# A change to a kernel

A Trainium2 kernel in Tile for eight cores. Each change is traced through the code before it is run; then its result is given, and at the end why.

## The inputs

From the reference program:

~~~python
D_MODEL = 1024
BATCH = 1
SEQ = 256
DEPTH = 2
PLE_DIM = 256
D_FF = 2752
M_HEADS = 4
M_HEAD_DIM = 256
M_WIDTH = M_HEADS * M_HEAD_DIM
M_CHUNK = 64
CONV_K = 4
A_Q_HEADS = 16
A_KV_HEADS = 4
A_HEAD_DIM = 64
A_GROUP = A_Q_HEADS // A_KV_HEADS
A_WIDTH = A_Q_HEADS * A_HEAD_DIM
A_KV_WIDTH = A_KV_HEADS * A_HEAD_DIM
WINDOW = 128
A_BLOCK = 128
EPS = 1e-6
N_IN = 4 * M_WIDTH + 2 * M_HEADS + A_WIDTH + 2 * A_KV_WIDTH + 2 * D_MODEL
kernel_name = "hybrid_mlstm_swa_macaron_ple"
_drawn_inputs = setup_float32
def setup_float32(seed: int = 0) -> dict:
    key = jax.random.key(0)
    ks = jax.random.split(key, 32)
    def w(k, fan_in, fan_out, scale=1.0):
        return jax.random.normal(k, (DEPTH, fan_in, fan_out), jnp.float32) * (scale * fan_in ** -0.5)
    def gain(k, n):
        return 1.0 + 0.05 * jax.random.normal(k, (DEPTH, n), jnp.float32)
    f_bias = jnp.linspace(3.0, 6.0, M_HEADS, dtype=jnp.float32)[None, :] + 0.1 * jax.random.normal(ks[10], (DEPTH, M_HEADS), jnp.float32)
    return {
        "x": jax.random.normal(ks[0], (BATCH, SEQ, D_MODEL), jnp.float32),
        "p": jax.random.normal(ks[1], (DEPTH, BATCH, SEQ, PLE_DIM), jnp.float32),
        "ffn1_norm": gain(ks[2], D_MODEL),
        "ffn1_w_gate": w(ks[3], D_MODEL, D_FF),
        "ffn1_w_up": w(ks[4], D_MODEL, D_FF),
        "ffn1_w_down": w(ks[5], D_FF, D_MODEL, 0.5),
        "mix_norm": gain(ks[6], D_MODEL),
        "w_in": w(ks[7], D_MODEL, N_IN),
        "m_conv_w": jax.random.normal(ks[8], (DEPTH, CONV_K, 2 * M_WIDTH), jnp.float32) * (CONV_K ** -0.5),
        "m_conv_b": 0.02 * jax.random.normal(ks[9], (DEPTH, 2 * M_WIDTH), jnp.float32),
        "m_igate_b": 0.1 * jax.random.normal(ks[11], (DEPTH, M_HEADS), jnp.float32),
        "m_fgate_b": f_bias,
        "m_out_norm": gain(ks[12], M_WIDTH),
        "a_q_norm": gain(ks[13], A_HEAD_DIM),
        "a_k_norm": gain(ks[14], A_HEAD_DIM),
        "a_sinks": 0.5 * jax.random.normal(ks[15], (DEPTH, A_Q_HEADS), jnp.float32),
        "w_branch_m": w(ks[16], M_WIDTH, D_MODEL),
        "w_branch_a": w(ks[17], A_WIDTH, D_MODEL),
        "w_out": w(ks[18], D_MODEL, D_MODEL, 0.5),
        "ffn2_norm": gain(ks[19], D_MODEL),
        "ffn2_w_gate": w(ks[20], D_MODEL, D_FF),
        "ffn2_w_up": w(ks[21], D_MODEL, D_FF),
        "ffn2_w_down": w(ks[22], D_FF, D_MODEL, 0.5),
        "ple_norm": gain(ks[23], D_MODEL),
        "ple_gate_w": w(ks[24], D_MODEL, D_MODEL),
        "ple_proj_w": w(ks[25], PLE_DIM, D_MODEL, 0.5),
    }
def setup_float32(seed=0):
    import zlib
    import numpy as np
    out = dict(_drawn_inputs(seed))
    spreads = {}
    factors = {'ffn1_norm': 3.786,
     'mix_norm': 3.174,
     'm_conv_b': 46.192,
     'm_igate_b': 200.0,
     'm_out_norm': 5.676,
     'a_q_norm': 8.0,
     'a_k_norm': 8.0,
     'a_sinks': 56.852,
     'ffn2_norm': 4.157,
     'ple_norm': 37.663}
    for name, (base, spread) in spreads.items():
        noise = np.random.default_rng([zlib.crc32(name.encode()), seed]).standard_normal(out[name].shape)
        drawn = base * np.exp(spread * noise) if base else spread * noise
        out[name] = __import__('jax').numpy.asarray(drawn.astype(out[name].dtype))
    for name, factor in factors.items():
        out[name] = (out[name] * factor).astype(out[name].dtype)
    return out
def setup_inputs():
    return {k: jnp.asarray(v).astype(jnp.bfloat16) for k, v in setup_float32(0).items()}
~~~

## The kernel

This version passes the check below. Parts that the changes do not touch are left out, as marked.

~~~python
import math
import concourse.bass as bass
from concourse import mybir
BF = mybir.dt.bfloat16
HF = mybir.dt.float16
F32 = mybir.dt.float32
AF = mybir.ActivationFunctionType
ALU = mybir.AluOpType
AX = mybir.AxisListType
GROUP = [list(range(8))]
ALL = ("core_a", "core_b", "hbm")
PAIR = ("core_a", "core_b")
P = 128
T = 256
KC = 8
EPS = 1e-6
HALF = (slice(0, 128), slice(128, 256))
def input_shard_spec():
    return {
        "ffn1_w_gate": (None, None, ALL),
        "ffn1_w_up": (None, None, ALL),
        "ffn1_w_down": (None, ALL, None),
# ... lines 23 to 38 left out
def kernel(tc, ins, outs):
    nc = tc.nc
    pid = nc.sync.partition_id()
    head = nc.sync.snap(pid // 2)
    with (
        tc.sbuf_pool(name="const", bufs=1) as cp,
        tc.sbuf_pool(name="wts", bufs=1) as wp,
        tc.sbuf_pool(name="exch", bufs=1) as xp,
        tc.sbuf_pool(name="work", bufs=2) as kp,
        tc.psum_pool(name="ps", bufs=1) as pp,
    ):
        Kernel(tc, nc, ins, outs, pid, head, cp, wp, xp, kp, pp).run()
class Kernel:
    def __init__(self, tc, nc, ins, outs, pid, head, cp, wp, xp, kp, pp):
        self.tc, self.nc, self.ins, self.outs = tc, nc, ins, outs
        self.pid, self.head = pid, head
        self.cp, self.wp, self.xp, self.kp, self.pp = cp, wp, xp, kp, pp
    def const(self, name, shape, dt):
        return self.cp.tile(shape, dt, name=name, tag=name)
    def work(self, name, shape, dt, bufs=2):
        if name in ("it", "ft", "ab", "lf", "nm"):
            return self.kp.tile(shape, dt, name=name, tag="rowf", bufs=3)
        if name in ("am", "d2", "hm", "ma", "mm", "tp", "pls", "t1", "gz"):
            return self.kp.tile(shape, dt, name=name, tag="f32", bufs=4)
        if name in ("hb", "ho"):
            return self.kp.tile(shape, dt, name=name, tag={"hb": "hg", "ho": "sq"}[name], bufs=2)
        if name in ("aqk", "ar", "tg", "asq", "qn", "act", "hmb", "ha", "mg", "e2"):
            bufs = 1
        return self.kp.tile(shape, dt, name=name, tag=name, bufs=bufs)
    def psA(self, name, dt=F32, shape=None):
        return self.pp.tile(shape or [P, 512], dt, name=name, tag="A", bufs=4)
    def psB(self, name, dt=F32, shape=None):
        return self.pp.tile(shape or [P, 512], dt, name=name, tag="B", bufs=3)
    def psS(self, name, dt=F32, shape=None):
        return self.pp.tile(shape or [P, 512], dt, name=name, tag="S", bufs=1)
    def run(self):
        nc, tc = self.nc, self.tc
        self.h = self.const("hres", [P, T], F32)
        self.last = None
        self.load_x()
        self.plan()
        self.need("f1", 0)
        self.need("mixif", 0)
        self.need("mixaqk", 0)
        self.small_params()
        self.consts()
        self.pend = []
        self.sem_i = self.hi = self.ai = 0
        self.shared = {}
        with tc.collective(replica_groups=GROUP, shared_outs=self.exchange_tiles(), sems=54) as cc:
            self.cc = cc
            eng = mybir.EngineType
            guard = tc.manual_schedule(engines={eng.PE, eng.Activation, eng.DVE, eng.Pool})
            guard.__enter__()
            self.first_input()
            self.masks()
            for L in range(2):
                self.ffn(L, "f1", 2 + L)
                self.mix(L, 4 + L)
                self.ffn(L, "f2", 6 + L)
                self.ple(L, 1 if L == 0 else None)
            guard.__exit__(None, None, None)
    def table(self, name):
        self.nc.scalar.preload_act_table_set({"silu": "silu_and_others", "ln": "natural_log_exp_and_others"}[name])
    def mm(self, *a, **k):
        self.last = self.nc.tensor.matmul(*a, **k)
        return self.last
    def warm(self, n):
        if n <= 0:
            return
        pw = self.psS("wm")
        for _ in range(n):
            self.nc.tensor.matmul(pw[:], self.wz[:, 0:P], self.wz[:], start=True, stop=True)
    def emit(self, gate):
        key, cost, fn = self.queue.pop(0)
        d = fn()
        if gate is not None:
            self.tc.add_manual_dep(d.ins, gate.ins.name, mybir.DependencyInfo(mybir.DependencyClass.Sync, mybir.DependencyReason.DATA), reason="weight load pacing")
        return cost
    def pump(self, us):
        self.credit = min(self.credit + us, 2.0)
        while self.queue and self.credit > 0.5 * self.queue[0][1]:
            self.credit -= self.emit(self.last)
    def need(self, nm, L):
        while any(q[0] == (nm, L) for q in self.queue):
            self.emit(self.last)
        return self.W[{"mix": "mix", "pps": "ple"}.get(nm[:3], nm), L]
    def plan(self):
        nc, ins = self.nc, self.ins
        pid, head = self.pid, self.head
        self.W, self.queue, self.credit = {}, [], 0.0
        W = self.W
        def lazy(key, name, shape, bufs=2):
            def get():
                d = W.setdefault(key, {})
                if name not in d:
                    d[name] = self.wtile(name, shape, bufs)
                return d[name]
            return get
        def add(key, cost, out, src):
            self.queue.append((key, cost, lambda: nc.sync.dma_start(out=out(), in_=src())))
        def ffn(L, nm, key):
            key = (key, L)
            wg, wu, wd = lazy(key, "wg", [P, KC, 344]), lazy(key, "wu", [P, KC, 344]), lazy(key, "wd", [P, 3, 1024])
            for t, n in ((wg, "_w_gate"), (wu, "_w_up")):
                for k in (0, 4):
                    add(key, 1.0, lambda t=t, k=k: t()[:, k : k + 4, :], lambda n=n, k=k: ins[nm + n][L].rearrange("(k p) f -> p k f", p=P)[:, k : k + 4, :])
            d = ins[nm + "_w_down"]
            for m in range(2):
                add(key, 0.75, lambda m=m: wd()[:, m, :], lambda m=m: d[L, m * P : (m + 1) * P, :])
            add(key, 0.5, lambda: wd()[0:88, 2, :], lambda: d[L, 256:344, :])
# ... lines 150 to 152 left out
            def sub(n):
                return ("mix" + n, L)
            def sl(s, t, c0, off, n, cost, ks=(0, 8)):
                add(sub(s), cost, lambda: t()[:, ks[0] : ks[1], c0 : c0 + n], lambda: win[L, :, bass.ds(off, n)].rearrange("(k p) f -> p k f", p=P)[:, ks[0] : ks[1], :])
# ... lines 157 to 177 left out
        def ple(L):
            key = ("ple", L)
            wg, wp, pn = lazy(key, "wpg", [P, KC, P]), lazy(key, "wpp", [P, 2, P]), lazy(key, "pn", [P, 2, T])
            kp = ("pps", L)
            add(kp, 0.4, lambda: pn()[:], lambda: ins["p"][L, 0].rearrange("(a p) f -> p a f", p=P))
            add(kp, 0.4, lambda: wp()[:], lambda: ins["ple_proj_w"][L].rearrange("(k p) f -> p k f", p=P))
            return lambda: add(key, 1.4, lambda: wg()[:], lambda: ins["ple_gate_w"][L].rearrange("(k p) f -> p k f", p=P))
        for L in range(2):
# ... lines 186 to 190 left out
    def share(self, L, name, shape, dt, init=None, bufs=1):
        key = (L, name)
        if key not in self.shared:
            t = self.work(name, shape, dt, bufs=bufs)
            if init is not None:
                init(t)
            self.shared[key] = t
        return self.shared[key]
    def consts(self):
# ... lines 200 to 203 left out
        self.ident = self.const("ident", [P, P], BF)
        nc.gpsimd.memset(self.ident[:], 1.0)
        nc.gpsimd.affine_select(self.ident[:], self.ident[:], pattern=[[-1, P]], compare_op=ALU.is_equal, fill=0.0, base=0, channel_multiplier=1)
        nc.vector.tensor_copy(self.identf[:], self.ident[:])
        self.identh = self.const("identh", [P, P], HF)
        nc.vector.tensor_copy(self.identh[:], self.ident[:])
        self.ones = self.const("ones", [P, P], BF)
        nc.vector.memset(self.ones[:], 1.0)
        self.inv_d = self.const("inv_d", [8, 1], BF)
        nc.vector.memset(self.inv_d[:], 1.0 / 1024)
# ... lines 214 to 228 left out
        nc.vector.memset(self.lneps[:], math.log(EPS))
        self.onerow = self.const("onerow", [1, T], F32)
        nc.vector.memset(self.onerow[:], 1.0)
        self.mone = self.const("mone", [1, P], F32)
        nc.vector.memset(self.mone[:], -1.0)
        self.onerowb = self.const("onerowb", [1, P], BF)
        nc.vector.memset(self.onerowb[:], 1.0)
    def masks(self):
        nc = self.nc
        self.maskT = self.const("maskT", [P, 1, P], F32)
        nc.gpsimd.memset(self.maskT[:], 0.0)
        nc.gpsimd.affine_select(self.maskT[:], self.maskT[:], pattern=[[0, 1], [1, P]], compare_op=ALU.is_ge, fill=-1e30, base=0, channel_multiplier=-1)
        self.maskA = self.const("maskA", [P, 2, 2, P], F32)
        nc.gpsimd.memset(self.maskA[:], 0.0)
        nc.gpsimd.affine_select(self.maskA[:, :, 0, :], self.maskA[:, :, 0, :], pattern=[[0, 2], [1, P]], compare_op=ALU.is_gt, fill=-1e30, base=0, channel_multiplier=-1)
        nc.gpsimd.affine_select(self.maskA[:, :, 1, :], self.maskA[:, :, 1, :], pattern=[[0, 2], [-1, P]], compare_op=ALU.is_ge, fill=-1e30, base=0, channel_multiplier=1)
    def exchange_tiles(self):
        xp = self.xp
        n = 3
        self.hT = [xp.tile([P, KC, T], HF, name=f"hT{i}", tag=f"hT{i}") for i in range(n)]
        self.st = [xp.tile([8, T], BF, name=f"st{i}", tag=f"st{i}") for i in range(n)]
        self.a2a = [xp.tile([P, KC, T], HF, name=f"a2a{i}", tag=f"a2a{i}") for i in range(2)]
        self.hmG = xp.tile([P, KC, T], HF, name="hmG", tag="hmG")
        self.haG = xp.tile([P, KC, T], HF, name="haG", tag="haG")
        self.mgG = xp.tile([P, KC, T], HF, name="mgG", tag="mgG")
        self.outG = xp.tile([P, 2, KC, P], BF, name="outG", tag="outG")
        return [t[:] for t in [*self.hT, *self.st, *self.a2a, self.hmG, self.haG, self.mgG, self.outG]]
    def sem(self):
        s = self.cc.sems[self.sem_i]
        self.sem_i += 1
        return s
    def gather(self, dst, src, pat="R p f -> S p R f", **kw):
        s = self.sem()
        kw = kw or {"repeat": pat}
        inc = self.cc.remote_dma_broadcast_einops(dst, src, remote_sem=s, **kw)
        self.cc.wait_inc(s, inc, acquire=[dst])
    def load_x(self):
        nc = self.nc
        x = self.ins["x"]
        self.xa = self.kp.tile([P, 2, 1024], BF, name="xa", tag="dn", bufs=1)
        for a in range(2):
            nc.sync.dma_start(out=self.xa[:, a, :], in_=x[0, a * P : (a + 1) * P, :])
        self.xo = self.const("xo", [P, 2, P], BF)
        self.prow = self.const("prow", [10, P], BF)
        self.frow = self.const("frow", [8, P], BF)
        ins = self.ins
        nc.scalar.dma_start(out=self.frow[:], in_=ins["ffn1_norm"][0].rearrange("(k p) -> k p", p=P))
        self.crow = self.const("crow", [10, 512], BF)
    def small_params(self):
        nc, ins = self.nc, self.ins
        nc.sync.dma_start(out=self.prow[0:2, :], in_=ins["ffn1_norm"][:, bass.ds(self.pid * P, P)])
        nc.sync.dma_start(out=self.xo[:], in_=ins["x"][0, :, bass.ds(self.pid * P, P)].rearrange("(a p) f -> p a f", p=P))
        for o in range(2):
            nc.sync.dma_start(out=self.crow[0:8, o * 256 : (o + 1) * 256], in_=ins["m_conv_w"][:, :, bass.ds(self.head * 256 + o * 1024, 256)].rearrange("l j c -> (l j) c"))
            nc.sync.dma_start(out=self.crow[8:10, o * 256 : (o + 1) * 256], in_=ins["m_conv_b"][:, bass.ds(self.head * 256 + o * 1024, 256)])
    def first_input(self):
# ... lines 285 to 292 left out
        junk = self.kp.tile([P, 1024], BF, name="junk", tag="sc", bufs=2)
# ... lines 294 to 305 left out
    def param_loads(self):
        nc, ins = self.nc, self.ins
        for i, n in enumerate(("mix_norm", "ffn2_norm", "ple_norm", "m_out_norm")):
            nc.scalar.dma_start(out=self.prow[2 + 2 * i : 4 + 2 * i, :], in_=ins[n][:, :])
        self.arow = self.const("arow", [4, P], BF)
        for i, n in enumerate(("a_q_norm", "a_k_norm")):
            nc.scalar.dma_start(out=self.arow[2 * i : 2 * i + 2, 0:64], in_=ins[n][:, :])
        self.sinkb = self.const("sink_b", [P, 4], BF)
        nc.scalar.dma_start(out=self.sinkb[:], in_=ins["a_sinks"][:, :].flatten()[None, :].to_broadcast([P, 4]))
        self.gbb = self.const("gb_b", [1, 4], BF)
        nc.scalar.dma_start(out=self.gbb[:, 0:2], in_=ins["m_igate_b"][:, :].rearrange("l o -> o l"))
        nc.scalar.dma_start(out=self.gbb[:, 2:4], in_=ins["m_fgate_b"][:, :].rearrange("l o -> o l"))
    def conv_params(self):
# ... lines 319 to 321 left out
        pw = self.psS("pgp", BF, [P, 16])
        nc.tensor.transpose(pw[:, 0:10], self.prow[:], self.ident[0:10, 0:10])
        nc.tensor.transpose(pw[:, 10:14], self.arow[:], self.ident[0:4, 0:4])
        nc.vector.tensor_copy(self.gp[:], pw[:, 0:10])
        self.ga = self.const("ga", [P, 4], F32)
        nc.vector.tensor_copy(self.ga[:], pw[:, 10:14])
        self.gph = self.const("gph", [P, 8], F32)
        nc.vector.tensor_scalar(self.gph[:], self.gp[:, 0:8], 0.5, None, ALU.mult)
        self.g_mo = self.const("g_mo", [P, 2], F32)
        nc.vector.tensor_scalar(self.g_mo[:], self.gp[:, 8:10], 0.5, None, ALU.mult)
        self.g_aqm = self.const("g_aqm", [P, 2, 2], F32)
        nc.vector.memset(self.g_aqm[:], 0.0)
        for e in range(2):
            es = slice(e * 64, (e + 1) * 64)
            nc.vector.tensor_copy(self.g_aqm[es, :, e], self.ga[es, 0:2])
        self.g_ak = self.ga[:, 2:4]
        self.sink = self.const("sink", [P, 4], F32)
        nc.vector.tensor_copy(self.sink[:], self.sinkb[:])
        self.gb = self.const("gb", [1, 4], F32)
        nc.vector.tensor_copy(self.gb[:], self.gbb[:])
        self.cwp = self.const("cwp", [P, 4, 10], F32)
        pc = self.psS("pcw", BF, [P, 4, 16])
        for i in range(4):
            nc.tensor.transpose(pc[:, i, 0:10], self.crow[:, i * P : (i + 1) * P], self.ident[0:10, 0:10])
        nc.vector.tensor_copy(self.cwp[:], pc[:, :, 0:10])
        pt = self.psS("pt", BF, [P, T])
        for a in range(2):
            nc.tensor.transpose(pt[:, a * P : (a + 1) * P], self.xo[:, a, :], self.ident[:])
        nc.vector.tensor_copy(self.h[:], pt[:])
    def conv_diag(self, L):
        nc = self.nc
        dg = self.wp.tile([P, 4, 4, P], BF, name="dg", tag="dg", bufs=1)
        for i in range(4):
            for j in range(4):
                nc.vector.tensor_scalar(dg[:, i, j, :], self.ident[:], self.cwp[:, i, 4 * L + j : 4 * L + j + 1], None, ALU.mult)
        return dg
    def wtile(self, name, shape, bufs):
        return self.wp.tile(shape, BF, name=name, tag=name, bufs=bufs)
    def pre_h(self, gi):
        if gi is None:
            return None
        hgp = self.work("hgp", [P, T], F32, bufs=1)
        self.nc.vector.tensor_scalar(hgp[:], self.h[:], self.gp[:, gi : gi + 1], None, ALU.mult)
        return hgp
    def send_h(self, x, src, hgp, gi):
        nc = self.nc
        ts = HALF[x]
        i = self.hi % 3
        hg = self.work("hg", [P, P], HF)
        nc.vector.scalar_tensor_tensor(hg[:], src, self.gph[:, gi : gi + 1], hgp[:, ts], ALU.mult, ALU.add)
        self.gather(self.hT[i][:, :, ts], hg[:])
        nc.vector.scalar_tensor_tensor(self.h[:, ts], src, 0.5, self.h[:, ts], ALU.mult, ALU.add)
        sq = self.work("sq", [P, P], BF)
        nc.scalar.activation(sq[:], self.h[:, ts], AF.Square)
        self.hi += x
        return sq
    def send_st(self, x, sq):
        nc = self.nc
        ts = HALF[x]
        i = (self.hi - x) % 3
        ps = self.psS("pst", F32, [1, P])
        nc.tensor.matmul(ps[:], self.ones[:, 0:1], sq[:], start=True, stop=True)
        row = self.work("row", [1, P], BF)
        nc.scalar.activation(row[:], ps[:], AF.Copy)
        self.gather(self.st[i][:, ts], row[:], pat="R p f -> S (R p) f")
    def defer(self, x, sq):
        self.pend.append((x, sq))
    def flush(self):
        for x, sq in self.pend:
            self.send_st(x, sq)
        self.pend = []
    def recv(self):
        i = (self.hi - 1) % 3
        return self.hT[i], self.st[i]
    def rstd_col(self, x, st):
        nc = self.nc
        rcol = self.work("rcol", [P, 1], F32, bufs=4)
        vc = self.work("vc", [P, 1], F32)
        if st is None:
            nc.vector.tensor_scalar(vc[:], self.xms[:, x : x + 1], EPS, None, ALU.add)
        else:
            ps = self.psS("pcol", F32, [P, 1])
            self.mm(ps[:], st[:, HALF[x]], self.inv_d[:], start=True, stop=True)
            nc.vector.tensor_scalar(vc[:], ps[:], EPS, None, ALU.add)
        nc.gpsimd.tensor_tensor(rcol[:], vc[:], self.nhalf[:, 0:1], ALU.pow)
        return rcol
    def rstd_row(self, x, rcol, R):
        pr = self.psS("pr", F32, [P, P])
        self.mm(pr[:], rcol[:].to_broadcast([P, P]), self.identf[:], start=True, stop=True)
        self.nc.scalar.activation(R[:, HALF[x]], pr[:], AF.Copy)
    def ffn(self, L, nm, gnext):
        nc = self.nc
        w = self.need(nm, L)
        wg, wu, wd = w["wg"], w["wu"], w["wd"]
        if (nm, L) == ("f1", 0):
            hT, st = self.xT, None
        else:
            hT, st = self.recv()
        a2a = self.a2a[self.ai % 2]
        self.ai += 1
        act = self.work("act", [P, 3, T], HF)
        R = self.work("R", [P, T], F32, 1)
        def pgu(x, m, pg, slot, mid=None):
            mw = 128 if m < 2 else 88
            for u, wt in enumerate((wg, wu)):
                for k in range(KC):
                    self.mm(pg[0:mw, slot, u, :], wt[:, k, m * P : m * P + mw], hT[:, k, HALF[x]], start=(k == 0), stop=(k == 7))
                    if k == 0 and u == 0 and (x == 0 or (nm, L) != ("f1", 0)):
                        self.pump(1.35)
                self.flush()
        def evict(x, m0, n, mw, pg):
            ts = HALF[x]
            rb = R[0:mw, ts][:, None, :].to_broadcast([mw, n, P])
            t1 = self.work("t1", [P, 2, P], F32)
            nc.vector.tensor_tensor(t1[0:mw, 0:n, :], pg[0:mw, 0:n, 0, :], rb, ALU.mult)
            sg = self.work("sg", [P, 2, P], HF)
            nc.scalar.activation(sg[0:mw, 0:n, :], t1[0:mw, 0:n, :], AF.Silu)
            t2 = self.work("t2", [P, 2, P], HF)
            nc.vector.tensor_tensor(t2[0:mw, 0:n, :], pg[0:mw, 0:n, 1, :], rb, ALU.mult)
            nc.vector.tensor_tensor(act[0:mw, m0 : m0 + n, ts], sg[0:mw, 0:n, :], t2[0:mw, 0:n, :], ALU.mult)
        for x in range(2):
            pg = self.psB("pgu", F32, [P, 2, 2, P])
            pgu(x, 0, pg, 0)
            rcol = self.rstd_col(x, st)
            pgu(x, 1, pg, 1)
            self.rstd_row(x, rcol, R)
            evict(x, 0, 2, P, pg)
            pg = self.psB("pgu", F32, [P, 2, 2, P])
            pgu(x, 2, pg, 0)
            evict(x, 2, 1, 88, pg)
        dn = self.work("dn", [P, 2, KC, P], HF, 1)
        for x in range(2):
            ts = HALF[x]
            pd = [self.psA(f"pd{i}", F32, [P, 4, P]) for i in range(2)]
            for m in range(3):
                mw = 128 if m < 2 else 88
                for c in range(KC):
                    self.mm(pd[c // 4][:, c % 4, :], wd[0:mw, m, c * P : (c + 1) * P], act[0:mw, m, ts], start=(m == 0 and c % 4 == 0), stop=(m == 2), skip_group_check=True)
            nc.vector.tensor_copy(dn[:, x, 0:4, :], pd[0][:])
            nc.scalar.activation(dn[:, x, 4:8, :], pd[1][:], AF.Copy)
            self.gather(a2a[:, :, ts], dn[:, x], rearrange="R p S f -> S p R f")
        if (nm, L) == ("f1", 0):
            self.conv_params()
        hgp = self.pre_h(gnext)
        if nm == "f1":
            self.table("ln")
            self.prep_mix(L)
        self.warm(2)
        self.hop("po", lambda x, k: (self.ident[:], a2a[:, k, HALF[x]]), hgp, gnext)
    def hop(self, name, operands, hgp, gnext):
        sq = None
        for x in range(2):
            po = self.psB(name, F32, [P, P])
            for k in range(KC):
                lhs, rhs = operands(x, k)
                self.mm(po[:], lhs, rhs, start=(k == 0), stop=(k == 7))
            sq = self.send_h(x, po[:], hgp, gnext)
            if x == 0:
                self.warm(3)
                self.send_st(0, sq)
        self.defer(1, sq)
    def prep_mix(self, L):
        nc = self.nc
        self.need("mixif", L)
        w = self.need("mixaqk", L)
        w["if"] = self.wtile("wif", [P, KC, 33], 2)
        head = nc.gpsimd.snap(nc.gpsimd.partition_id() // 2)
        nc.gpsimd.memset(w["if"][:], 0.0)
        for i in range(2):
            nc.gpsimd.tensor_copy(w["if"][:, :, 32 * i : 32 * i + 1], w["wifr"][:, :, bass.ds(head + 4 * i, 1)])
        nc.gpsimd.tensor_copy(w["waqk"][:, :, 192:256], w["waqk"][:, :, 128:192])
    def mix(self, L, gnext):
        nc = self.nc
        hT, st = self.recv()
        w = self.need("mixaqk", L)
        Ls = slice(L, L + 1)
        W = lambda n, s, d, b=2: self.work(n, s, d, bufs=b)
# ... lines 499 to 502 left out
        kn = W("kn", [P, T], HF, 1)
        rB = W("rB", [1, T], F32, 1)
        rC = W("rC", [1, T], F32, 1)
        rG = W("rG", [1, T], F32, 1)
        cc = W("ccol", [P, 2], F32, 1)
        dg = self.conv_diag(L)
        hgp = self.pre_h(gnext)
        paq = self.psB("paq", F32, [P, 2, T])
        for x in range(2):
            for i in range(2):
                for k in range(KC):
                    self.mm(paq[:, i, HALF[x]], w["waqk"][:, k, i * P : (i + 1) * P], hT[:, k, HALF[x]], start=(k == 0), stop=(k == 7))
                    if k == 0:
                        self.pump(0.8)
                self.flush()
        asq = W("asq", [P, 2, T], BF)
        nc.scalar.activation(asq[:], paq[:], AF.Square)
        pR = self.psS("pR", F32, [P, T])
        self.mm(pR[:], self.inv8[:], st[:], start=True, stop=True)
        R = W("R", [P, T], F32, 1)
        nc.scalar.activation(R[:], pR[:], AF.Ln, bias=self.epsc[:])
        nc.scalar.activation(R[:], R[:], AF.Exp, scale=-0.5)
        pif = self.psB("pif", F32, [33, T])
        for k in range(KC):
            self.mm(pif[:], w["if"][:, k, :], hT[:, k, :], start=(k == 0), stop=(k == 7))
            if k == 0:
                self.pump(1.0)
        ift = W("ift", [33, T], F32, 1)
        nc.vector.tensor_tensor(ift[:], pif[:], R[0:33], ALU.mult)
        ft = W("ft", [1, T], F32)
        nc.vector.tensor_scalar(ft[:], ift[32:33, :], self.gb[:, 2 + L : 3 + L], None, ALU.add)
        pss = self.psA("pss", F32, [P, 2, T])
        for i in range(2):
            self.mm(pss[:, i, :], self.eps8[:], st[:], start=(i == 0), stop=False, skip_group_check=True)
        for i in range(2):
            self.mm(pss[:, i, :], self.blk[:], asq[:, i, :], start=False, stop=True, skip_group_check=True)
        pcol = self.psS("pcol", F32, [P, 2])
        for a in range(2):
            self.mm(pcol[:, a : a + 1], st[:, HALF[a]], self.inv_d[:], start=True, stop=True)
        ar = W("ar", [P, 2, T], F32)
        nc.scalar.activation(ar[:], pss[:], AF.Ln, bias=self.eps2[:])
        nc.scalar.activation(ar[:], ar[:], AF.Exp, scale=-0.5)
        ab = W("ab", [1, T], F32)
        nc.scalar.activation(ab[:], ft[:], AF.Abs)
        nc.scalar.activation(ab[:], ab[:], AF.Exp, scale=-1.0)
        nc.scalar.activation(ab[:], ab[:], AF.Ln, bias=1.0)
        rcol = W("rcol2", [P, 2], F32)
        nc.scalar.activation(rcol[:], pcol[:], AF.Ln, bias=self.epsc[:])
        nc.scalar.activation(rcol[:], rcol[:], AF.Exp, scale=-0.5)
        qn = W("qn", [P, 2, T], HF)
        nc.vector.scalar_tensor_tensor(kn[:], paq[:, 1, :], self.g_ak[:, Ls], ar[:, 1, :], ALU.mult, ALU.mult)
        for e in range(2):
            nc.vector.scalar_tensor_tensor(qn[:, e, :], paq[:, 0, :], self.g_aqm[:, L, e : e + 1], ar[:, 0, :], ALU.mult, ALU.mult)
        lf = W("lf", [1, T], F32)
        nc.vector.scalar_tensor_tensor(lf[:], ft[:], 0.0, ab[:], ALU.min, ALU.subtract)
        nc.vector.tensor_tensor_scan(rB[:], self.onerow[:], lf[:], 0.0, ALU.mult, ALU.add)
        self.need("mixv", L)
        for a in range(2):
            pv = self.psB("pv", F32, [P, 320])
            for k in range(KC):
                self.mm(pv[:], hT[:, k, HALF[a]], w["wv"][:, k, :], start=(k == 0), stop=(k == 7))
                if k == 0:
                    self.pump(2.0)
            nc.scalar.activation(v[:, a, :], pv[:], AF.Copy, scale=rcol[:, a : a + 1])
        pscs = []
        for a in range(2):
            psc = self.psA("psc", F32, [P, 2, (a + 1) * P])
            pscs.append(psc)
            for e in range(2):
                self.mm(psc[:, e, :], qn[:, e, HALF[a]], kn[:, 0 : (a + 1) * P], start=True, stop=True)
        scs = {}
        def soft(a):
            nk = a + 1
            sc = W("sc", [P, 2, nk * P], F32)
            mk = self.maskA[:, :, 2 - nk : 2, :].rearrange("p e n k -> p e (n k)")
            nc.vector.scalar_tensor_tensor(sc[:], pscs[a][:], 0.125, mk, ALU.mult, ALU.add)
            mx = W("mx", [P, 2], F32)
            nc.vector.tensor_reduce(mx[:], sc[:], AX.X, ALU.max)
            snk = self.sink[:, 2 * L : 2 * L + 2]
            nc.vector.tensor_tensor(mx[:], mx[:], snk, ALU.max)
            nmx = W("nmx", [P, 2], F32)
            nc.vector.tensor_scalar(nmx[:], mx[:], -1.0, None, ALU.mult)
            es_ = W("es_", [P, 2], F32)
            nc.vector.tensor_tensor(es_[:], snk, mx[:], ALU.subtract)
            pe = W("pe", [P, 2, nk * P], F32)
            rs = W("rs", [P, 2], F32)
            for e in range(2):
                nc.scalar.activation(pe[:, e, :], sc[:, e, :], AF.Exp, bias=nmx[:, e : e + 1], accum_out=rs[:, e : e + 1])
            nc.scalar.activation(es_[:], es_[:], AF.Exp)
            scs[a] = (nk, pe, rs, es_)
        pTs = {}
        def probs(a):
            nk, pe, rs, es_ = scs[a]
            nc.vector.tensor_tensor(rs[:], rs[:], es_[:], ALU.add)
            nc.vector.reciprocal(rs[:], rs[:])
            pb = W("pb", [P, 2, nk * P], HF)
            for e in range(2):
                nc.vector.tensor_scalar(pb[:, e, :], pe[:, e, :], rs[:, e : e + 1], None, ALU.mult)
            ptp = self.psS("ptp", HF, [P, 2, 2, P])
            for e in range(2):
                for n in range(nk):
                    nc.tensor.transpose(ptp[:, e, n, :], pb[:, e, n * P : (n + 1) * P], self.identh[:])
            pT = W("pT", [P, 2, 2, P], HF)
            nc.vector.tensor_copy(pT[:, :, 0:nk, :], ptp[:, :, 0:nk, :])
            pTs[a] = (nk, pT)
        pzs = {}
        def qmm(i):
            pz = pzs[i] = self.psB("pz", F32, [P, T])
            for k in range(KC):
                self.mm(pz[:], w["wqk"][:, k, i * P : (i + 1) * P], hT[:, k, :], start=(k == 0), stop=(k == 7))
                if k == 0:
                    self.pump(1.5)
        def zev(i):
            nc.vector.tensor_tensor(z[:, i, 3 : 3 + T], pzs[i][:], R[:], ALU.mult)
        gz = W("gz3", [P, 3, T], HF, 1)
        tg = W("tg", [P, 3, T], HF)
        def gmm(i):
            pg = self.psB("pg3", F32, [P, T])
            for k in range(KC):
                self.mm(pg[:], w["wgt"][:, k, i * P : (i + 1) * P], hT[:, k, :], start=(k == 0), stop=(k == 7))
                if k == 0 and i == 0:
                    self.pump(1.0)
            nc.vector.tensor_tensor(gz[:, i, :], pg[:], R[:], ALU.mult)
        self.need("mixqk", L)
        qmm(0)
        soft(0)
        nc.vector.scalar_tensor_tensor(rC[:], ift[0:1, :], self.gb[:, Ls], rB[:], ALU.add, ALU.subtract)
        nc.vector.tensor_tensor_scan(rG[:], self.onerow[:], rC[:], 0.0, ALU.mult, ALU.max)
        qmm(1)
        pG = self.psA("pG")
        self.mm(pG[:, 0:T], self.mone[:], rG[:], start=True, stop=True)
        pc = self.psS("pc", F32, [P, 2])
        for a in range(2):
            self.mm(pc[:, a : a + 1], rC[:, HALF[a]], self.onerow[:, 0:1], start=True, stop=True)
        soft(1)
        zev(0)
        nc.vector.tensor_copy(cc[:], pc[:])
        am = W("am3", [P, 3, P], F32, 1)
        nc.vector.tensor_tensor(am[:, 0, :], pG[:, 0:P], self.maskT[:, 0, :], ALU.add)
        nc.vector.tensor_tensor(am[:, 2, :], pG[:, P:T], self.maskT[:, 0, :], ALU.add)
        zev(1)
        nm = W("nm", [1, T], F32)
        nc.gpsimd.tensor_tensor(nm[:], rB[:], rG[:], ALU.add)
        nc.vector.tensor_scalar(nm[:], nm[:], -28.0, None, ALU.max)
        nc.scalar.activation(am[:, 0, :], am[:, 0, :], AF.Exp, bias=cc[:, 0:1])
        nc.scalar.activation(am[:, 1, :], pG[:, P:T], AF.Exp, bias=cc[:, 0:1])
        nc.scalar.activation(am[:, 2, :], am[:, 2, :], AF.Exp, bias=cc[:, 1:2])
        e2 = W("e2", [1, T], BF)
        nc.scalar.activation(e2[:], nm[:], AF.Exp, scale=-2.0, bias=self.lneps[:])
        self.table("silu")
        qmm(2)
        qmm(3)
        probs(0)
        zev(2)
        zev(3)
        self.need("mixg", L)
        for i in range(4):
            pcv = self.psB("pcv", F32, [P, T])
            for j in range(4):
                self.mm(pcv[:], dg[:, i, j, :], z[:, i, j : j + T], start=(j == 0), stop=(j == 3))
            nc.scalar.activation(qk[:, i, :], pcv[:], AF.Silu, bias=self.cb(L, i))
        probs(1)
        Pms, hms, sqns, d2s = [], [], [], []
        for x in range(2):
            pS = self.psB("pS", F32, [P, 2, P])
            for j in range(x + 1):
                for d in range(2):
                    self.mm(pS[:, j, :], qk[:, 2 + d, HALF[j]], qk[:, d, HALF[x]], start=(d == 0), stop=(d == 1))
            Pm = W("Pm", [P, 2, P], HF)
            nc.vector.scalar_tensor_tensor(Pm[:, 0 : x + 1, :], pS[:, 0 : x + 1, :], 0.0625, am[:, x : 2 * x + 1, :], ALU.mult, ALU.mult)
            Pms.append(Pm)
        pha = self.psS("pha", F32, [P, T])
        for a in range(2):
            nk, pT = pTs[a]
            for e in range(2):
                for n in range(nk):
                    self.mm(pha[e * 64 : (e + 1) * 64, HALF[a]], v[:, n, 256:320], pT[:, e, n, :], start=(n == 0), stop=(n == nk - 1))
        ha = W("ha", [P, T], HF)
        nc.vector.tensor_copy(ha[:], pha[:])
        self.gather(self.haG[:], ha[:])
        self.mm(pG[:, T : 2 * T], self.onerowb[:], e2[:], start=True, stop=True)
        gmm(0)
        nc.scalar.activation(tg[:, 0, :], gz[:, 0, :], AF.Tanh, scale=0.5)
        self.table("ln")
        nc.vector.tensor_scalar(tg[:, 0, :], tg[:, 0, :], 1.0, None, ALU.add)
        for x in range(2):
            Pm = Pms[x]
            pn = self.psA("pn", F32, [P, 3, P])
            for i in range(3):
                for j in range(x + 1):
                    lhs = v[:, j, i * P : (i + 1) * P] if i < 2 else self.ones[:]
                    self.mm(pn[:, i, :], lhs, Pm[:, j, :], start=(j == 0), stop=(j == x))
            sqn = W("sqn", [P, 2, P], BF)
            nc.scalar.activation(sqn[:], pn[:, 0:2, :], AF.Square, scale=1.0 / 16)
            d2 = W("d2", [P, P], F32)
            nc.scalar.activation(d2[:], pn[:, 2, :], AF.Square, scale=1e-3)
            hm1 = W("hm1", [P, P], F32)
            nc.vector.scalar_tensor_tensor(hm1[:], pn[:, 0, :], self.g_mo[:, Ls], tg[:, 0, HALF[x]], ALU.mult, ALU.mult)
            hms.append(hm1)
            sqns.append(sqn)
            d2s.append(d2)
        hmb = W("hmb", [P, 2, P], HF)
        for x in range(2):
            pq = self.psB("pq", F32, [P, P])
            for i in range(2):
                self.mm(pq[:], self.ones[:], sqns[x][:, i, :], start=(i == 0), stop=(i == 1))
            d2 = d2s[x]
            nc.vector.tensor_tensor(d2[:], d2[:], pG[:, T + x * P : T + (x + 1) * P], ALU.max)
            nc.vector.scalar_tensor_tensor(d2[:], d2[:], 1e-19, pq[:], ALU.max, ALU.add)
            nc.scalar.activation(d2[:], d2[:], AF.Ln)
            nc.scalar.activation(d2[:], d2[:], AF.Exp, scale=-0.5)
        for x in range(2):
            self.hm_out(x, hmb, hms[x], d2s[x])
        self.table("silu")
        gmm(2)
        gmm(1)
        nc.scalar.activation(tg[:, 1:3, :], gz[:, 1:3, :], AF.Tanh, scale=0.5)
        self.need("mixb", L)
        pa = self.psB("pa", F32, [P, T])
        for k in range(KC):
            self.mm(pa[:], w["wb"][:, 1, k, :], self.haG[:, k, :], start=(k == 0), stop=(k == 7))
        ma = W("ma", [P, T], F32)
        nc.vector.scalar_tensor_tensor(ma[:], tg[:, 2, :], 1.0, pa[:], ALU.add, ALU.mult)
        mg = W("mg", [P, 2, P], HF)
        for x in range(2):
            ts = HALF[x]
            pm = self.psB("pm", F32, [P, P])
            for k in range(KC):
                self.mm(pm[:], w["wb"][:, 0, k, :], self.hmG[:, k, ts], start=(k == 0), stop=(k == 7))
            mm = W("mm", [P, P], F32)
            nc.vector.scalar_tensor_tensor(mm[:], tg[:, 1, ts], 1.0, pm[:], ALU.add, ALU.mult)
            nc.vector.tensor_tensor(mg[:, x, :], mm[:], ma[:, ts], ALU.add)
            self.gather(self.mgG[:, :, ts], mg[:, x, :])
        self.ple_proj(L)
        self.warm(2)
        self.hop("po2", lambda x, k: (w["wb"][:, 2, k, :], self.mgG[:, k, HALF[x]]), hgp, gnext)
    def hm_out(self, x, hmb, hm1, d2):
        self.nc.vector.tensor_tensor(hmb[:, x, :], hm1[:], d2[:], ALU.mult)
        self.gather(self.hmG[:, :, HALF[x]], hmb[:, x, :])
    def cb(self, L, i):
        return self.cwp[:, i, 8 + L : 9 + L]
    def ple_proj(self, L):
        nc = self.nc
        w = self.need("pps", L)
        wp, pn = w["wpp"], w["pn"]
        pT = self.kp.tile([P, 2, T], BF, name="plT", tag="asq", bufs=1)
        for f in range(2):
            ptp = self.psS("pltp", BF, [P, T])
            for a in range(2):
                nc.tensor.transpose(ptp[:, a * P : (a + 1) * P], pn[:, a, f * P : (f + 1) * P], self.ident[:])
            nc.vector.tensor_copy(pT[:, f, :], ptp[:])
        pl = self.psB("pl", F32, [P, T])
        for f in range(2):
            self.mm(pl[:], wp[:, f, :], pT[:, f, :], start=(f == 0), stop=(f == 1))
        pls = self.pls = self.kp.tile([P, T], HF, name="plsb", tag="plsb", bufs=1)
        nc.vector.tensor_copy(pls[:], pl[:])
    def ple(self, L, gnext):
        nc = self.nc
        w = self.need("ple", L)
        wg, pls = w["wpg"], self.pls
        hT, st = self.recv()
        hgp = self.pre_h(gnext)
        R = self.work("R", [P, T], F32, 1)
        pg = self.psB("plg", F32, [P, T])
        rcols = []
        for x in range(2):
            for k in range(KC):
                self.mm(pg[:, HALF[x]], wg[:, k, :], hT[:, k, HALF[x]], start=(k == 0), stop=(k == 7))
            self.flush()
            rcols.append(self.rstd_col(x, st))
        for x in range(2):
            ts = HALF[x]
            self.rstd_row(x, rcols[x], R)
            gzp = self.work("gzp", [P, P], F32)
            nc.vector.tensor_tensor(gzp[:], pg[:, ts], R[:, ts], ALU.mult)
            tp = self.work("tp", [P, P], F32)
            nc.scalar.activation(tp[:], gzp[:], AF.Tanh, scale=0.5)
            nc.vector.scalar_tensor_tensor(tp[:], tp[:], 1.0, pls[:, ts], ALU.add, ALU.mult)
            if gnext is not None:
                sq = self.send_h(x, tp[:], hgp, gnext)
                if x == 0:
                    self.send_st(0, sq)
                else:
                    self.defer(1, sq)
            else:
                self.finish(x, tp)
    def finish(self, x, tp):
        nc = self.nc
        hb = self.work("hb", [P, P], BF)
        nc.vector.scalar_tensor_tensor(hb[:], tp[:], 0.5, self.h[:, HALF[x]], ALU.mult, ALU.add)
        pt = self.psS("ptf", BF, [P, P])
        nc.tensor.transpose(pt[:], hb[:], self.ident[:])
        ho = self.work("ho", [P, P], BF)
        nc.scalar.activation(ho[:], pt[:], AF.Copy)
        self.gather(self.outG[:, x, :, :], ho[:])
        nc.sync.dma_start(out=self.outs[0][0, HALF[x], :], in_=self.outG[:, x, :, :].rearrange("p r f -> p (r f)"))
~~~

## The check

Each version is built for the chip and then run in the instruction-level simulator with its race detector on. The run must end, and the outputs must be finite and agree with the reference within bounds. A version can fail by a data race, a semaphore race, a deadlock, NaN or inf, wrong values, a read of memory that it has not written, or a refusal by the build. The simulator fills memory that was never written with NaN and refuses most reads of bytes that still belong to an earlier tile. Tile gives a tile its slot at its first write; tiles of one tag take their slots in the order in which the code first writes them, while other ready work may be reordered; a deadlock over slots is found when the kernel is built.

## Change 1, to the kernel above

~~~diff
--- before.py
+++ after.py
@@ -235,13 +235,13 @@
         nc.vector.memset(self.onerowb[:], 1.0)
     def masks(self):
         nc = self.nc
-        self.maskT = self.const("maskT", [P, 1, P], F32)
+        self.maskT = self.const("maskT", [P, P], BF)
         nc.gpsimd.memset(self.maskT[:], 0.0)
-        nc.gpsimd.affine_select(self.maskT[:], self.maskT[:], pattern=[[0, 1], [1, P]], compare_op=ALU.is_ge, fill=-1e30, base=0, channel_multiplier=-1)
-        self.maskA = self.const("maskA", [P, 2, 2, P], F32)
+        nc.gpsimd.affine_select(self.maskT[:], self.maskT[:], pattern=[[1, P]], compare_op=ALU.is_ge, fill=-1e30, base=0, channel_multiplier=-1)
+        self.maskA = self.const("maskA", [P, 2, P], BF)
         nc.gpsimd.memset(self.maskA[:], 0.0)
-        nc.gpsimd.affine_select(self.maskA[:, :, 0, :], self.maskA[:, :, 0, :], pattern=[[0, 2], [1, P]], compare_op=ALU.is_gt, fill=-1e30, base=0, channel_multiplier=-1)
-        nc.gpsimd.affine_select(self.maskA[:, :, 1, :], self.maskA[:, :, 1, :], pattern=[[0, 2], [-1, P]], compare_op=ALU.is_ge, fill=-1e30, base=0, channel_multiplier=1)
+        nc.gpsimd.affine_select(self.maskA[:, 0, :], self.maskA[:, 0, :], pattern=[[1, P]], compare_op=ALU.is_gt, fill=-1e30, base=0, channel_multiplier=-1)
+        nc.gpsimd.affine_select(self.maskA[:, 1, :], self.maskA[:, 1, :], pattern=[[-1, P]], compare_op=ALU.is_ge, fill=-1e30, base=0, channel_multiplier=1)
     def exchange_tiles(self):
         xp = self.xp
         n = 3
@@ -337,6 +337,8 @@
         self.g_ak = self.ga[:, 2:4]
         self.sink = self.const("sink", [P, 4], F32)
         nc.vector.tensor_copy(self.sink[:], self.sinkb[:])
+        self.sink8 = self.const("sink8", [P, 4], F32)
+        nc.vector.tensor_scalar(self.sink8[:], self.sink[:], 8.0, None, ALU.mult)
         self.gb = self.const("gb", [1, 4], F32)
         nc.vector.tensor_copy(self.gb[:], self.gbb[:])
         self.cwp = self.const("cwp", [P, 4, 10], F32)
@@ -427,8 +429,7 @@
                 for k in range(KC):
                     self.mm(pg[0:mw, slot, u, :], wt[:, k, m * P : m * P + mw], hT[:, k, HALF[x]], start=(k == 0), stop=(k == 7))
                     if k == 0 and u == 0 and (x == 0 or (nm, L) != ("f1", 0)):
-                        self.pump(1.35)
-                self.flush()
+                        self.pump(0.0 if x + m == 0 else 1.6)
         def evict(x, m0, n, mw, pg):
             ts = HALF[x]
             rb = R[0:mw, ts][:, None, :].to_broadcast([mw, n, P])
@@ -443,6 +444,7 @@
             pg = self.psB("pgu", F32, [P, 2, 2, P])
             pgu(x, 0, pg, 0)
             rcol = self.rstd_col(x, st)
+            self.flush()
             pgu(x, 1, pg, 1)
             self.rstd_row(x, rcol, R)
             evict(x, 0, 2, P, pg)
@@ -543,7 +545,7 @@
         nc.scalar.activation(ar[:], pss[:], AF.Ln, bias=self.eps2[:])
         nc.scalar.activation(ar[:], ar[:], AF.Exp, scale=-0.5)
         ab = W("ab", [1, T], F32)
-        nc.scalar.activation(ab[:], ft[:], AF.Abs)
+        nc.vector.scalar_tensor_tensor(ab[:], ft[:], -1.0, ft[:], ALU.mult, ALU.max)
         nc.scalar.activation(ab[:], ab[:], AF.Exp, scale=-1.0)
         nc.scalar.activation(ab[:], ab[:], AF.Ln, bias=1.0)
         rcol = W("rcol2", [P, 2], F32)
@@ -568,26 +570,28 @@
         for a in range(2):
             psc = self.psA("psc", F32, [P, 2, (a + 1) * P])
             pscs.append(psc)
+            mk = self.maskA[:, 1 - a : 2, :]
             for e in range(2):
-                self.mm(psc[:, e, :], qn[:, e, HALF[a]], kn[:, 0 : (a + 1) * P], start=True, stop=True)
+                self.mm(psc[:, e, :], self.ident[:], mk, start=(e == 0), stop=False, skip_group_check=True)
+        for a in range(2):
+            for e in range(2):
+                self.mm(pscs[a][:, e, :], qn[:, e, HALF[a]], kn[:, 0 : (a + 1) * P], start=False, stop=True, skip_group_check=True)
         scs = {}
         def soft(a):
             nk = a + 1
-            sc = W("sc", [P, 2, nk * P], F32)
-            mk = self.maskA[:, :, 2 - nk : 2, :].rearrange("p e n k -> p e (n k)")
-            nc.vector.scalar_tensor_tensor(sc[:], pscs[a][:], 0.125, mk, ALU.mult, ALU.add)
+            psc = pscs[a]
             mx = W("mx", [P, 2], F32)
-            nc.vector.tensor_reduce(mx[:], sc[:], AX.X, ALU.max)
-            snk = self.sink[:, 2 * L : 2 * L + 2]
-            nc.vector.tensor_tensor(mx[:], mx[:], snk, ALU.max)
+            nc.vector.tensor_reduce(mx[:], psc[:], AX.X, ALU.max)
+            cols = slice(2 * L, 2 * L + 2)
+            nc.vector.tensor_tensor(mx[:], mx[:], self.sink8[:, cols], ALU.max)
             nmx = W("nmx", [P, 2], F32)
-            nc.vector.tensor_scalar(nmx[:], mx[:], -1.0, None, ALU.mult)
+            nc.vector.tensor_scalar(nmx[:], mx[:], -0.125, None, ALU.mult)
             es_ = W("es_", [P, 2], F32)
-            nc.vector.tensor_tensor(es_[:], snk, mx[:], ALU.subtract)
+            nc.vector.tensor_tensor(es_[:], self.sink[:, cols], nmx[:], ALU.add)
             pe = W("pe", [P, 2, nk * P], F32)
             rs = W("rs", [P, 2], F32)
             for e in range(2):
-                nc.scalar.activation(pe[:, e, :], sc[:, e, :], AF.Exp, bias=nmx[:, e : e + 1], accum_out=rs[:, e : e + 1])
+                nc.scalar.activation(pe[:, e, :], psc[:, e, :], AF.Exp, bias=nmx[:, e : e + 1], scale=0.125, accum_out=rs[:, e : e + 1])
             nc.scalar.activation(es_[:], es_[:], AF.Exp)
             scs[a] = (nk, pe, rs, es_)
         pTs = {}
@@ -626,27 +630,27 @@
         self.need("mixqk", L)
         qmm(0)
         soft(0)
+        soft(1)
         nc.vector.scalar_tensor_tensor(rC[:], ift[0:1, :], self.gb[:, Ls], rB[:], ALU.add, ALU.subtract)
         nc.vector.tensor_tensor_scan(rG[:], self.onerow[:], rC[:], 0.0, ALU.mult, ALU.max)
         qmm(1)
-        pG = self.psA("pG")
-        self.mm(pG[:, 0:T], self.mone[:], rG[:], start=True, stop=True)
+        pG = self.psA("pG", F32, [P, 3, P])
+        for i, a in enumerate((0, 1, 1)):
+            self.mm(pG[:, i, :], self.mone[:], rG[:, HALF[a]], start=(i == 0), stop=(i == 1), skip_group_check=True)
+        for i in (0, 2):
+            self.mm(pG[:, i, :], self.ident[:], self.maskT[:], start=False, stop=True, skip_group_check=True)
         pc = self.psS("pc", F32, [P, 2])
         for a in range(2):
             self.mm(pc[:, a : a + 1], rC[:, HALF[a]], self.onerow[:, 0:1], start=True, stop=True)
-        soft(1)
+        nc.vector.tensor_copy(cc[:], pc[:])
         zev(0)
-        nc.vector.tensor_copy(cc[:], pc[:])
         am = W("am3", [P, 3, P], F32, 1)
-        nc.vector.tensor_tensor(am[:, 0, :], pG[:, 0:P], self.maskT[:, 0, :], ALU.add)
-        nc.vector.tensor_tensor(am[:, 2, :], pG[:, P:T], self.maskT[:, 0, :], ALU.add)
         zev(1)
         nm = W("nm", [1, T], F32)
         nc.gpsimd.tensor_tensor(nm[:], rB[:], rG[:], ALU.add)
         nc.vector.tensor_scalar(nm[:], nm[:], -28.0, None, ALU.max)
-        nc.scalar.activation(am[:, 0, :], am[:, 0, :], AF.Exp, bias=cc[:, 0:1])
-        nc.scalar.activation(am[:, 1, :], pG[:, P:T], AF.Exp, bias=cc[:, 0:1])
-        nc.scalar.activation(am[:, 2, :], am[:, 2, :], AF.Exp, bias=cc[:, 1:2])
+        for i, a in enumerate((0, 0, 1)):
+            nc.scalar.activation(am[:, i, :], pG[:, i, :], AF.Exp, bias=cc[:, a : a + 1])
         e2 = W("e2", [1, T], BF)
         nc.scalar.activation(e2[:], nm[:], AF.Exp, scale=-2.0, bias=self.lneps[:])
         self.table("silu")
@@ -660,6 +664,7 @@
             pcv = self.psB("pcv", F32, [P, T])
             for j in range(4):
                 self.mm(pcv[:], dg[:, i, j, :], z[:, i, j : j + T], start=(j == 0), stop=(j == 3))
+            self.pump(1.0)
             nc.scalar.activation(qk[:, i, :], pcv[:], AF.Silu, bias=self.cb(L, i))
         probs(1)
         Pms, hms, sqns, d2s = [], [], [], []
@@ -680,7 +685,6 @@
         ha = W("ha", [P, T], HF)
         nc.vector.tensor_copy(ha[:], pha[:])
         self.gather(self.haG[:], ha[:])
-        self.mm(pG[:, T : 2 * T], self.onerowb[:], e2[:], start=True, stop=True)
         gmm(0)
         nc.scalar.activation(tg[:, 0, :], gz[:, 0, :], AF.Tanh, scale=0.5)
         self.table("ln")
@@ -703,12 +707,13 @@
             d2s.append(d2)
         hmb = W("hmb", [P, 2, P], HF)
         for x in range(2):
-            pq = self.psB("pq", F32, [P, P])
+            pq = self.psB("pq", F32, [P, 2, P])
+            self.mm(pq[:, 1, :], self.onerowb[:], e2[:, HALF[x]], start=True, stop=True, skip_group_check=True)
             for i in range(2):
-                self.mm(pq[:], self.ones[:], sqns[x][:, i, :], start=(i == 0), stop=(i == 1))
+                self.mm(pq[:, 0, :], self.ones[:], sqns[x][:, i, :], start=False, stop=(i == 1), skip_group_check=True)
             d2 = d2s[x]
-            nc.vector.tensor_tensor(d2[:], d2[:], pG[:, T + x * P : T + (x + 1) * P], ALU.max)
-            nc.vector.scalar_tensor_tensor(d2[:], d2[:], 1e-19, pq[:], ALU.max, ALU.add)
+            nc.vector.tensor_tensor(d2[:], d2[:], pq[:, 1, :], ALU.max)
+            nc.vector.scalar_tensor_tensor(d2[:], d2[:], 1e-19, pq[:, 0, :], ALU.max, ALU.add)
             nc.scalar.activation(d2[:], d2[:], AF.Ln)
             nc.scalar.activation(d2[:], d2[:], AF.Exp, scale=-0.5)
         for x in range(2):
@@ -768,8 +773,9 @@
         for x in range(2):
             for k in range(KC):
                 self.mm(pg[:, HALF[x]], wg[:, k, :], hT[:, k, HALF[x]], start=(k == 0), stop=(k == 7))
+            rcols.append(self.rstd_col(x, st))
             self.flush()
-            rcols.append(self.rstd_col(x, st))
+        tps = []
         for x in range(2):
             ts = HALF[x]
             self.rstd_row(x, rcols[x], R)
@@ -777,15 +783,17 @@
             nc.vector.tensor_tensor(gzp[:], pg[:, ts], R[:, ts], ALU.mult)
             tp = self.work("tp", [P, P], F32)
             nc.scalar.activation(tp[:], gzp[:], AF.Tanh, scale=0.5)
-            nc.vector.scalar_tensor_tensor(tp[:], tp[:], 1.0, pls[:, ts], ALU.add, ALU.mult)
+            tps.append(tp)
+        for x in range(2):
+            tp = tps[x]
+            nc.vector.scalar_tensor_tensor(tp[:], tp[:], 1.0, pls[:, HALF[x]], ALU.add, ALU.mult)
             if gnext is not None:
-                sq = self.send_h(x, tp[:], hgp, gnext)
-                if x == 0:
-                    self.send_st(0, sq)
-                else:
-                    self.defer(1, sq)
+                tps[x] = self.send_h(x, tp[:], hgp, gnext)
             else:
                 self.finish(x, tp)
+        if gnext is not None:
+            self.send_st(0, tps[0])
+            self.defer(1, tps[1])
     def finish(self, x, tp):
         nc = self.nc
         hb = self.work("hb", [P, P], BF)
~~~

### Trace

1. Hunks in order.
   - `masks`: `maskT` becomes [128,128] BF and `maskA` [128,2,128] BF.
   - `conv_params`: new const `sink8`, [128,4] F32.
   - `ffn`: pump amounts change; `flush` moves from `pgu` to after `rstd_col` (S tag, `st`).
   - `mix`: Abs moves to DVE; the score mask enters PSUM by identity matmuls (A tag); `soft` reads PSUM; `soft(1)` runs earlier; `pG` becomes [128,3,128]; `cc` copy moves up; a pump joins the conv loop; `e2` rows go into a second half of `pq` (B tag).
   - `ple`: `rstd_col` precedes `flush`; the tail splits into loops, with `send_st(0, ...)` after both `send_h` calls (`st` ring, `hi`).

2. Masks. Is the mask laid out as before? `ident.T @ maskA` gives the mask, partition = query. For a=0, `maskA[:, 1:2, :]` is the current block; for a=1, both blocks in order. The old slice `2 - nk : 2` gave the same ones. -1e30 is held in bf16 to its rounding, and 0 × -1e30 is finite. `self.mm(psc[:, e, :], self.ident[:], mk, ...)` gives a [P,nk,P] operand for a [P,nk*P] output; the element counts agree, 128 and 256. Whether the builder wants equal ranks does not follow from the printed lines, so no failure is claimed there.

3. Accumulation bits of `psc`. e=0 has `start=True`, clearing the bank's bits; e=1 has `start=False` on clear bits and overwrites. The tile is at most 2·256·4 = 2048 bytes, one bank. The `qn`/`kn` matmuls then add, since the mask matmuls set the bits. The Trainium skill's PSUM page states this clear-then-overwrite behaviour for disjoint columns; the two e halves are disjoint columns. The value is raw score plus mask, and 0.125 is applied in the Exp.

4. Softmax arithmetic. `mx = max(8s, raw)`, `nmx = -mx/8`, `es_ = sink + nmx`, exponent `0.125*raw + nmx`. It equals the old formula. `sink8` is written in `conv_params`, called in the first ffn before any `mix`. PSUM reads by DVE and ACT are legal, one PSUM input each.

5. `pG`. i=0 starts the bank, i=1 overwrites on clear bits, i=2 likewise; the mask is then added to 0 and 2. Exps read segments 0, 1, 2 with cc columns 0, 0, 1, as before. `cc` is copied before them. Size is 1536 bytes. The A ring sees pss, psc0, psc1, pG in four slots, then pn twice, each slot freed by readers already issued earlier. That closes.

6. `pq`. `pq[:, 1, :]` starts the bank; `pq[:, 0, :]` overwrites with `start=False` on clear bits for i=0 and adds for i=1. The DVE reads one PSUM operand per instruction: first `pq[:, 1, :]` with `d2`, then `pq[:, 0, :]` with `d2`. `e2` lives until then in its own tag. Sound.

7. Abs replacement. `max(-ft, ft)` is |ft|, SBUF only. Correct.

8. Pump. The queue keeps its order and `need` still drains before use; the gate `self.last` is an already issued matmul. Does the conv-loop pump load a tile still in use? Every `wtile` tag shown has slot tracking, and queue order is unchanged. No cycle appears in the printed lines.

9. `flush` after `rstd_col` in `ffn`. Does x=0 read a half that the flush still has to send? `rstd_col(0, st)` reads `st[:, HALF[0]]`; the deferred send concerns x=1. The flush follows, then `pgu(0,1)`, and x=1 reads `HALF[1]` later. On the single S slot, `pcol` is freed by the `vc` op, then `pst`, then `pr`. No cycle. In `ple`, the first trip likewise reads half 0 before the flush, and the second reads half 1 after it.

10. `ple` tail with `gnext=1` (L=0). Which `st` tile does the moved `send_st(0, tps[0])` use? The lines: in `send_h`, `i = self.hi % 3` and `self.hi += x`; in `send_st`, `i = (self.hi - x) % 3`. By hand: ffn f1 hop uses tile 0 and leaves hi=1; mix hop tile 1, hi=2; f2 hop tile 2, hi=3. In all of these, `hop` calls `send_st(0, sq)` before `send_h(1)`, so hi is not yet raised. In `ple(0)`: `send_h(0)` has i = 3%3 = 0; `send_h(1)` has i = 0 and raises hi to 4. Then `send_st(0, ...)` computes (4-0)%3 = 1, so half 0 goes to `st[1]`. The deferred `send_st(1)` computes (4-1)%3 = 0, to `st[0]`, as intended.

11. The reader. `ffn(1, "f1")` calls `recv`: i = (4-1)%3 = 0, so `hT[0]`, `st[0]`. `rstd_col(0, st)` reads `st[0][:, 0:128]`. Was it ever written? Yes: the first ffn hop, hi=0, sent half 0 into `st[0]`. The exchange tile is the same one allocated in `exchange_tiles`, so no NaN and no foreign tile. It holds sums of squares of the residual after the first FFN, not after layer 0. The residual since gained the mixer, second FFN and PLE terms, so the first 128 tokens of layer 1's first FFN are scaled by a wrong, finite reciprocal root. That scale enters both gate and up, so its error is roughly squared, and it goes on into h and the output.

12. Does the stray write to `st[1]` race? Its earlier readers are in `ffn(0,"f2")`; each core's a2a data depends on `R`, hence on those reads, and the sender has received that a2a. The read-before-write order holds. Next, `ffn(1,"f1")`'s hop has hi=4 and writes `st[1]` half 0 again. The intervening write has no reader, so its order on a remote core rests on where `wait_inc` places the wait; the printed lines do not settle it. A race report is possible, not certain.

13. Slots in the split loop. `tp` twice in the f32 ring of 4, `gzp` two, `hg` two, `sq` two: both `sq` tiles live together and fit. `finish` keeps its order. No deadlock here.

14. Weighing. The stale `st[0]` half 0 occurs on every schedule and is finite. The double write to `st[1]` is the only other suspicion, and it depends on unseen wait placement. The forecast is wrong values, from the moved `send_st(0, ...)` computing its index after `hi` has been raised.

Verdict before the run: it gives wrong values (chance of passing: 3 in 100).

### Result

The version failed with a data race.

~~~text
concourse.bass_interp.WorkerRaceCondition: Worker process crashed during simulation: 1 (exit code 1), 2 (exit code 1), 3 (exit code 1), 4 (exit code 1), 5 (exit code 1), 6 (exit code 1), 7 (exit code 1), 8 (exit code 1)
Worker 1 raised bass_rust.RaceCondition: Multi-core race on st1_180: prior op issued by core 1, current op issued by core 1 (detected on core 0)
WRITE(st1_180) without proper synchronization with prior op WRITE(st1_180) that updates collective_23_88 to 16, but this WRITE only waited on collective_23_88 >= 0.
Prior Instruction I-1404 :  PL RemoteDMABroadcastHostgenTriggerAnt wait:S[Activation_88]>=72 out=[dt.bfloat16@st1_180_set:[[256, 8], [1, 128]]] in=[dt.bfloat16@row_1402_set:[[128, 1], [1, 128]]] contiguous_bytes=256 remote_sem=124 remote_sem_name=collective_23_88 local_sem_update=SyncUpdate(sync_type='semaphore', id=155, ant_name='DMAHOSTGEN0_88', update_mode='sem-add-imm', update_value=16, update_reg=None) src_stride_d=0 src_stride_i=0 src_stride_j=0 dst_stride_s=262144 dst_stride_i=0 dst_stride_j=0 dim_i=1 dim_j=1 dst_shared=False cce=0 cce_dtype=0 replica_group_size=8 port_peer_only=False   [cut]
Current Instruction I-1670 :  PL RemoteDMABroadcastHostgenTriggerAnt wait:S[Activation_88]>=83 out=[dt.bfloat16@st1_180_set:[[256, 8], [1, 128]]] in=[dt.bfloat16@row_1668_set:[[128, 1], [1, 128]]] contiguous_bytes=256 remote_sem=129 remote_sem_name=collective_28_88 local_sem_update=SyncUpdate(sync_type='semaphore', id=168, ant_name='DMAHOSTGEN1_88', update_mode='sem-add-imm', update_value=16, update_reg=None) src_stride_d=0 src_stride_i=0 src_stride_j=0 dst_stride_s=262144 dst_stride_i=0 dst_stride_j=0 dim_i=1 dim_j=1 dst_shared=False cce=0 cce_dtype=0 replica_group_size=8 port_peer_only=False [cut]
Prior Instruction Traceback:
File "kernel.py", line 50, in kernel
Kernel(tc, nc, ins, outs, pid, head, cp, wp, xp, kp, pp).run()
File "kernel.py", line 99, in run
self.ple(L, 1 if L == 0 else None)
File "kernel.py", line 795, in ple
[cut]
~~~

## Why change 1 failed

Another version passed the same check. Against the failing version:

~~~diff
--- before.py
+++ after.py
@@ -376,11 +376,11 @@
         sq = self.work("sq", [P, P], BF)
         nc.scalar.activation(sq[:], self.h[:, ts], AF.Square)
         self.hi += x
-        return sq
+        return sq, i
     def send_st(self, x, sq):
         nc = self.nc
         ts = HALF[x]
-        i = (self.hi - x) % 3
+        sq, i = sq
         ps = self.psS("pst", F32, [1, P])
         nc.tensor.matmul(ps[:], self.ones[:, 0:1], sq[:], start=True, stop=True)
         row = self.work("row", [1, P], BF)
~~~

`send_h` takes `i = self.hi % 3` and ends with `self.hi += x`; `send_st` recomputes `i = (self.hi - x) % 3`. That holds only if the half-0 statistics go out before half 1 raises `hi`. Change 1's `ple` runs both `send_h` calls first: `hi` goes 3 to 4, so `self.send_st(0, tps[0])` gives (4-0)%3 = 1, while the deferred half 1 gives 0. In the next hop `hi` is 4, and `send_st(0, sq)` rightly writes `st[1]` half 0 again.

Counting `sem()` calls over the printed gathers from 0, the `ple` send takes index 23 and the hop's send 28: I-1404 and I-1670. Nothing reads `st[1]` half 0 between, so no reader waits for `collective_23_88` before the second push; the message, detected on core 0, shows the second push waited only for >= 0. The rule is settled: `cc.wait_inc`, called as here, executes nothing by itself; by the message core 1 issued this push without being ordered after its first one's arrival on core 0.

The repair's `return sq, i` and `sq, i = sq` carry the tile number with the tile. That cures it: half 0 returns to `st[0]`.

On a chip there is harm (not run): `ffn(1, "f1")` reads `st[0]`, whose half 0 still holds sums from after the first FFN, so those tokens are scaled wrongly. The Trainium skill's DMA page also leaves the two pushes unordered.

The trace in hindsight. Steps 10 and 11 reach the cause correctly; steps 12 and 14 misjudge which symptom comes first. Step 12 says "The intervening write has no reader, so its order on a remote core rests on where `wait_inc` places the wait; the printed lines do not settle it", and step 14 ranks the race as merely possible.

The printed `gather` ends in `self.cc.wait_inc(s, inc, acquire=[dst])`, which executes no wait by itself. With no read of `st[1]` half 0 between the two `send_st(0, ...)` calls, no reader on core 0 waits for that count and passes this on to core 1, so nothing here ordered the second push after the first one's arrival. The detector reports such a pair wherever the increment lands. The second write also runs in layer 1's first hop, before outputs can be compared, so the race comes first.

Step 12's ordering against the earlier readers in `ffn(0,"f2")` concerns another pair. The wrong values of step 11 remain a real second effect of the same line (not run); the passing version has neither.

To carry over. When a change reorders sends whose ring slot is recomputed from a mutable counter, work out by hand which slot each call now gets. If a push lands in a slot that nobody reads before its next push, and nothing else orders the second push after the first one's arrival, expect a race report before any comparison of values.
